# A change to a kernel

A Trainium2 kernel in raw Bass. Each change is traced through the code before it is run; then its result is given, and at the end why.

## The inputs

From the reference program:

~~~python
D_MODEL = 1024
BATCH = 1
SEQ = 512
DEPTH = 2
MIX_WIDTH = D_MODEL
MLA_HEADS = 8
MLA_NOPE_DIM = 64
MLA_ROPE_DIM = 32
MLA_V_DIM = 64
MLA_Q_LORA = 384
MLA_KV_LORA = 256
MLA_WIDTH = MLA_HEADS * MLA_V_DIM
ROPE_THETA = 10000.0
Q_BLOCK = 128
CONV_CH = MIX_WIDTH - MLA_WIDTH
CONV_GROUPS = 8
CONV_K = 31
IN_COLS = MLA_Q_LORA + MLA_KV_LORA + MLA_ROPE_DIM + 2 * CONV_CH
D_FF = 2816
FFN_CONV_K = 3
EPS = 1e-6
N_MIXERS = 2
N_SSD_LAYERS = (DEPTH + 1) // 2
N_HGRN_LAYERS = DEPTH // 2
SSD_EXPAND = 2
SSD_D_INNER = SSD_EXPAND * D_MODEL
SSD_HEAD_DIM = 64
SSD_N_HEADS = SSD_D_INNER // SSD_HEAD_DIM
SSD_N_GROUPS = 4
SSD_HEADS_PER_GROUP = SSD_N_HEADS // SSD_N_GROUPS
SSD_D_STATE = 128
SSD_CONV_WIDTH = 4
SSD_CHUNK = 128
SSD_BC_DIM = SSD_N_GROUPS * SSD_D_STATE
SSD_CONV_DIM = SSD_D_INNER + 2 * SSD_BC_DIM
SSD_IN_DIM = SSD_D_INNER + SSD_CONV_DIM + SSD_N_HEADS
HGRN_EXPAND = 128
HGRN_N_HEADS = D_MODEL // HGRN_EXPAND
HGRN_HEAD_V = D_MODEL // HGRN_N_HEADS
def setup_inputs(seed=0):
    out = dict(first_inputs(seed))
    for name, value in second_inputs(seed + 1).items():
        if name != "x":
            out[name + "_2"] = value
    return out
def setup_inputs(seed=0):
    import zlib
    import numpy as np
    out = dict(_drawn_inputs(seed))
    spreads = {}
    factors = {'g_mix': 8.0,
     'g_q': 8.0,
     'g_kv': 8.0,
     'b_dw_conv': 4.575,
     'g_conv_ln': 8.0,
     'b_conv_ln': 8.0,
     'g_ffn': 4.776,
     'b_dw_ffn': 4.981,
     'g_final': 2.945,
     'ssd_conv_b_2': 6.57,
     'ssd_d_2': 8.0,
     'ssd_norm_w_2': 8.0,
     'hgrn_norm_w_2': 8.0}
    for name, (base, spread) in spreads.items():
        noise = np.random.default_rng([zlib.crc32(name.encode()), seed]).standard_normal(out[name].shape)
        drawn = base * np.exp(spread * noise) if base else spread * noise
        out[name] = __import__('jax').numpy.asarray(drawn.astype(out[name].dtype))
    for name, factor in factors.items():
        out[name] = (out[name] * factor).astype(out[name].dtype)
    return out
~~~

## The kernel

This version passes the check below. Parts that the changes do not touch are left out, as marked.

~~~python
import math
from contextlib import ExitStack
import numpy as np
import concourse.bass as bass
from concourse import mybir
F32 = mybir.dt.float32
F32R = mybir.dt.float32r
I32 = mybir.dt.int32
U8 = mybir.dt.uint8
ALU = mybir.AluOpType
ACT = mybir.ActivationFunctionType
AX = mybir.AxisListType.X
P = 128
S = 512
TT = S // P
D = 1024
KD = D // P
# ... lines 18 to 30 left out
BLK = 8 * P
R = 4
# ... lines 33 to 52 left out
HF = F2 // 2
# ... lines 54 to 95 left out
B_DT = 0
B_G = 1
B_SO = B_G + GROUPS * GB
B_PQ = [B_SO + 2 * KD, 0]
B_ML = [B_PQ[0] + 1, 0]
B_PG = [B_ML[0] + 2 * F2, 0]
B_H = B_PG[0] + 9
B_HO = B_H + 4 * HH
B_PQ[1] = B_HO + KD
B_ML[1] = B_PQ[1] + 1
B_PG[1] = B_ML[1] + 2 * F2
NBLK = NB1 + B_PG[1] + 9
A_IN = 0
A_K = A_IN + W_IN
A_Q = A_K + HEADS // 2
A_WO = A_Q + HEADS
A_UP = A_WO + KD
A_DN = A_UP + 2 * FT
A_ALL = A_DN + KD
X_DT = DEPTH * A_ALL
X_G = X_DT + 1
X_SO = X_G + GROUPS * GB
X_ML = [X_SO + KD, 0]
X_PG = [X_ML[0] + 2 * (HF + KD), 0]
X_H = X_PG[0] + KD
X_HO = X_H + 4 * HH
X_ML[1] = X_HO + KD
X_PG[1] = X_ML[1] + 2 * (HF + KD)
CONV_T = ["B", "C", "x0", "x1", "x2", "x3"]
TILES = [(0, "dt")] + [(0, c) for c in CONV_T]
for _g in range(GROUPS):
    TILES += [(_g, f"z{_t}") for _t in range(GT)]
    if _g + 1 < GROUPS:
        TILES += [(_g + 1, c) for c in CONV_T]
TILE_AT = {k: n for n, k in enumerate(TILES)}
MISC = []
for _g in range(GROUPS):
    MISC += [("bt", _g, 0), ("cb", _g, 0)] + [("xt", _g, c) for c in range(TT)] + [("st", _g, 0)]
    MISC += [("st", _g, 1), ("st", _g, 2)]
    if _g:
# ... lines 136 to 141 stand in the diff
    es = ExitStack()
    with es:
        def sem(name):
            return es.enter_context(nc.semaphore(name))
        top = [16512]
        def at(name, shape, dt=F32, off=None):
            size = int(np.prod(shape[1:])) * mybir.dt.size(dt)
            if off is None:
                off = top[0]
                top[0] += (size + 31) // 32 * 32
            return nc.alloc_sbuf_tensor_at(name, shape, dt, offset=off), off
        w_raw, _ = at("w_raw", [P, R, BLK])
        w_hi, _ = at("w_hi", [P, R, BLK], F32R)
        w_lo, _ = at("w_lo", [P, R, BLK], F32R)
        xres, _ = at("xres", [P, KD, S])
        x_hi, o_xhi = at("x_hi", [P, KD, S], F32R)
        x_lo, o_xlo = at("x_lo", [P, KD, S], F32R)
        ident, _ = at("ident", [P, P])
        ones, _ = at("ones", [P, P])
        rope_cs, o_rope = at("rope_cs", [P, S])
        rstd, _ = at("rstd", [P, S])
        root, o_root = at("root", [P, S])
        ssum, o_ssum = at("ssum", [P, S])
        sq, o_sq = at("sq", [P, 2, S])
        ones_r, o_onr = at("ones_r", [P, P], F32R)
        prm, _ = at("prm", [P, NPRM, 1])
        negmax, _ = at("negmax", [P, 2, TT])
        rowinv, _ = at("rowinv", [P, TT])
        consts, _ = at("consts", [P, 8])
        epsc, turn, eps2 = consts[:, 0:1], consts[:, 1:2], consts[:, 2:3]
        spare = {ACT.Sqrt: consts[:, 4:5], ACT.Silu: consts[:, 5:6], ACT.Exp: consts[:, 6:7]}
        half_mean, _ = at("half_mean", [P, P], F32, o_rope)
        row, _ = at("row", [P, 6, TT], F32, o_rope + 512)
        lbt, o_lbt = at("lbt", [P, 3, HH])
        rowm, _ = at("rowm", [P, 2, TT], F32, o_lbt)
        ecol, _ = at("ecol", [P, 3], F32, o_lbt + 32)
        ebias, _ = at("ebias", [P, 2, 1], F32, o_lbt + 64)
        top[0] = (top[0] + 127) // 128 * 128
        big = top[0]
        v_sb, _ = at("v_sb", [P, TT, HEADS, VW], F32, o_xhi)
# ... lines 182 to 251 left out
        y_parts = ([(y2_hi[:, k, :], y0_lo[:, k, :] if k < 3 else y3_lo[:, 0, :]) for k in range(4)]
                   + [(x_hi[:, k, :], x_lo[:, k, :]) for k in (4, 5, 6, 7, 0, 1, 2, 3)]
# ... lines 254 to 264 left out
        pp_kept = [pp_rest[:, 0, :], pp_rest[:, 1, :], pp_rest[:, 2, :], pf[:, 0, :]]
# ... lines 266 to 269 left out
        o_hi, o_lo = x_hi, x_lo
# ... lines 271 to 288 left out
        ps = [es.enter_context(nc.psum_tensor(f"ps{i}", [P, S], F32)) for i in range(8)]
# ... lines 290 to 296 left out
        acc_ready = sem("acc_ready")
# ... lines 298 to 325 left out
        s_out, out_ready = sem("s_out"), sem("out_ready")
# ... lines 327 to 332 left out
                                                            sem("h_ready"))
        csb_done, csb_read, dec_ready, m_ready = sem("csb_done"), sem("csb_read"), sem("dec_ready"), sem("m_ready")
        yh_done, y_read, yz_ready = sem("yh_done"), sem("y_read"), sem("yz_ready")
        gsum_ready, root2_ready, y_norm, y_hi_ready, y_split = (sem("gsum_ready"), sem("root2_ready"), sem("y_norm"),
                                                               sem("y_hi_ready"), sem("y_split"))
        t_new, mean_done, xc_ready, lsq_ready, lsq_used = (sem("t_new"), sem("mean_done"), sem("xc_ready"), sem("lsq_ready"),
                                                           sem("lsq_used"))
        lnu_ready, ln_ready2, x2_split = sem("lnu_ready"), sem("ln_ready2"), sem("x2_split")
        relu_ready, ahi_ready, a_split = sem("relu_ready"), sem("ahi_ready"), sem("a_split")
        p_round, p_split, pp_done, psg_ready, ple_x, ple_hi = (sem("p_round"), sem("p_split"), sem("pp_done"), sem("psg_ready"),
                                                               sem("ple_x"), sem("ple_hi"))
        pp_moved = sem("pp_moved")
        sk_ready, q0_ready, qk_ready, fch_ready = sem("sk_ready"), sem("q0_ready"), sem("qk_ready"), sem("fch_ready")
        q2_ready, vT_ready, sg2_ready, vt_done, vt_ready = (sem("q2_ready"), sem("vT_ready"), sem("sg2_ready"),
                                                            sem("vt_done"), sem("vt_ready"))
        hd_done, lv_done, pred_done, lv6_ready = sem("hd_done"), sem("lv_done"), sem("pred_done"), sem("lv6_ready")
        off_done, off_ready = sem("off_done"), sem("off_ready")
        inv_ready = sem("inv_ready")
        o2_done, osq_ready, ov_ready, ost_done, o2_ready, ohi_ready, o2_split = (
            sem("o2_done"), sem("osq_ready"), sem("ov_ready"), sem("ost_done"), sem("o2_ready"), sem("ohi_ready"),
            sem("o2_split"))
        block = es.enter_context(nc.Block())
        @block.sync
        def _(sp):
            x_in = xT.rearrange("(t p) s -> p t s", p=P)
            sp.dma_start(wtmp[64:128, :].bitcast(I32), pos_d.to_broadcast([64, S])).then_inc(s_prm, 16)
            sp.dma_start(prm[:, 0:PL, 0], prm_d[:, 0:PL]).then_inc(s_prm, 16)
            sp.dma_start(w_raw[:, 0, :], wts[0]).then_inc(w_loaded[0], 16)
            sp.dma_start(xres[:, 0:4, :], x_in[:, 0:4, :]).then_inc(s_x, 16)
            sp.dma_start(w_raw[:, 1, :], wts[1]).then_inc(w_loaded[1], 16)
            sp.dma_start(xres[:, 4:8, :], x_in[:, 4:8, :]).then_inc(s_p, 16)
            sp.dma_start(prm[:, PL:, 0], prm_d[:, PL:]).then_inc(s_id, 16)
            sp.dma_start(ident[:, :], ident_d).then_inc(s_id, 16)
            for s in range(2, R):
                sp.dma_start(w_raw[:, s, :], wts[s]).then_inc(w_loaded[s], 16)
            with sp.Fori(1, NBLK // R) as i:
                for s in range(R):
                    sp.wait_ge(w_split[s], i)
                    sp.dma_start(w_raw[:, s, :], wts[i * R + s]).then_inc(w_loaded[s], 16)
            for s in range(NBLK % R):
# ... lines 373 to 382 stand in the diff
                s, i = n % R, n // R
                pool.wait_ge(w_loaded[s], i * 16 + 16)
                if i:
                    pool.wait_ge(w_used[s], i + s // (R - 1))
                a, b = slice(0, BLK // 2), slice(BLK // 2, BLK)
                nc.gpsimd.tensor_scalar(w_hi[:, s, a], w_raw[:, s, a], 1.0, 0.0, ALU.mult, ALU.add).then_inc(w_rounded[s], 1)
                nc.gpsimd.tensor_scalar(w_hi[:, s, b], w_raw[:, s, b], 1.0, 0.0, ALU.mult, ALU.add).then_inc(w_rounded[s], 1)
                pool.wait_ge(w_rounded[s], 2 * i + 1)
                nc.gpsimd.tensor_tensor(w_lo[:, s, a], w_raw[:, s, a], w_hi[:, s, a].bitcast(F32), ALU.subtract)
                pool.wait_ge(w_rounded[s], 2 * i + 2)
                nc.gpsimd.tensor_tensor(w_lo[:, s, b], w_raw[:, s, b], w_hi[:, s, b].bitcast(F32), ALU.subtract)
                pool.drain().then_inc(w_split[s], 1)
            def conv_steps(l):
                y1 = yconv[:, POOL_CH, :]
                for a in range(N_ADDS):
                    pool.wait_ge(tap_made, l * CONV_K + a + 2)
                    if a:
                        pool.wait_ge(ptap, l * N_ADDS + a)
                    nc.gpsimd.tensor_tensor(y1, y1, ptmp[:, a % 3, :], ALU.add).then_inc(ptap, 1)
                    yield
            for l in range(DEPTH):
                steps = conv_steps(l)
                for n in range(LBLK):
                    if l == 0 and n == 2:
                        pool.wait_ge(x_split, KD)
                    if n == O_UP + 2:
                        pool.wait_ge(x_split, l * 3 * KD + 2 * KD)
                    split(l * LBLK + n)
                    for _ in range(POOL_TAPS.get(n, 0)):
                        next(steps)
            for n in range(DEPTH * LBLK, NBLK):
                if n == DEPTH * LBLK + B_DT + 4:
                    pool.wait_ge(x_split, DEPTH * 3 * KD + 2 * KD)
                split(n)
        @block.tensor
        def _(pe):
            def block_in(n):
                s = n[1] % R
                pe.wait_ge(w_split[s], n[0] + (n[1] // R + 1))
                return s
            passed = [R - 1]
            def three(out, whi, wlo, xhi, xlo, first, last):
                mm = nc.tensor.matmul(out, whi, xhi, start=first, stop=False)
                if passed:
                    mm.then_inc(w_used[passed.pop(0)], 1)
                mm = nc.tensor.matmul(out, whi, xlo, start=False, stop=False)
                if passed:
                    mm.then_inc(w_used[passed.pop(0)], 1)
                return nc.tensor.matmul(out, wlo, xhi, start=False, stop=last)
# ... lines 432 to 449 left out
            def mixer_stat(l, k):
                pe.wait_ge(sum_ready, l * 6 + (k + 1))
                for tt in range(TT):
                    c = slice(tt * P, (tt + 1) * P)
# ... lines 454 to 471 left out
            with pe.Fori(0, DEPTH) as l:
                lb = l * (LBLK // R)
                entered = {}
                for t, kt in IN_STEPS:
# ... lines 476 to 485 left out
                    mm = three(ps[b][:, :], w_hi[:, s, kt * P:(kt + 1) * P], w_lo[:, s, kt * P:(kt + 1) * P],
                               x_hi[:, kt, :], x_lo[:, kt, :], kt == 0, kt == KD - 1)
# ... lines 488 to 495 left out
                    mm.then_inc(acc_ready, 1)
# ... lines 497 to 506 left out
                for i, b in enumerate(K_BANK):
                    if b < 4:
                        bank(b, l * BU[b] + 1)
                    for kt, s in ((0, s0), (1, s1)):
                        mm = three(ps[b][:, :], w_hi[:, s, i * P:(i + 1) * P], w_lo[:, s, i * P:(i + 1) * P],
                                   kv_hi[:, kt, :], kv_lo[:, kt, :], kt == 0, kt == KKV - 1)
                    mm.then_inc(acc_ready, 1)
                def query(h):
                    bank(0, l * BU[0] + 1)
                    s = block_in((lb, O_UQ + h // 2))
                    for kt in range(KQ):
                        c = (h % 2) * Q_LORA + kt * P
                        mm = three(ps[0][:, :], w_hi[:, s, c:c + P], w_lo[:, s, c:c + P],
                                   cq_hi[:, kt, :], cq_lo[:, kt, :], kt == 0, kt == KQ - 1)
                    mm.then_inc(acc_ready, 1)
                    if h % 2:
                        passed.append(s)
                def values(tt):
# ... lines 525 to 528 left out
                    for kt, s in ((0, s0), (1, s1)):
                        c = slice(tt * P, (tt + 1) * P)
                        mm = three(ps[4 - tt % 2][:, :], kv_hi[:, kt, c], kv_lo[:, kt, c], w_hi[:, s, S:], w_lo[:, s, S:],
# ... lines 532 to 549 left out
                def scores(h, kt):
# ... lines 551 to 561 left out
                    c = slice(kt * P, (kt + 1) * P)
                    out = ps[4 - kt % 2][:, :]
                    three(out, k_hi[:, h, c], k_lo[:, h, c], q_hi[:, h % 2, :], q_lo[:, h % 2, :], True, False)
# ... lines 565 to 615 left out
                def mixed(n, ms, kts):
                    half, m0 = W_O_ORDER[n]
                    for m in ms:
# ... lines 619 to 621 left out
                        for kt in kts:
# ... lines 623 to 628 left out
                            mm = three(ps[b][:, :], w_hi[:, wo[n], c:c + P], w_lo[:, wo[n], c:c + P], yh, yl,
                                       half == 0 and kt == 0, half == 1 and kt == 3)
                        if half:
                            mm.then_inc(acc_ready, 1)
# ... lines 633 to 663 left out
                for j in range(4):
                    bank(j, l * BU[j] + 1)
                    s = block_in((lb, O_UP + j))
                    for kt in range(KD):
# ... lines 668 to 673 left out
                        mm = three(ps[j][:, :], w_hi[:, s, kt * P:(kt + 1) * P], w_lo[:, s, kt * P:(kt + 1) * P],
                                   raw_hi[kt], raw_lo[kt], kt == 0, kt == KD - 1)
                    mm.then_inc(acc_ready, 1)
                    passed.append(s)
                with pe.Fori(1, FT // 2) as i:
                    for j in range(4):
                        pe.wait_ge(acc_free[j], l * BU[j] + i + uses[j])
                        s = block_in((lb + i, O_UP + j))
                        for kt in range(KD):
                            if j == 0:
                                pe.wait_ge(x_split, l * 3 * KD + (2 * KD + kt + 1))
                            mm = three(ps[j][:, :], w_hi[:, s, kt * P:(kt + 1) * P], w_lo[:, s, kt * P:(kt + 1) * P],
                                       x_hi[:, kt, :], x_lo[:, kt, :], kt == 0, kt == KD - 1)
                        mm.then_inc(acc_ready, 1)
# ... lines 688 to 690 left out
                for m in range(KD):
                    b = m % 4
                    bank(b, l * BU[b] + 1)
                    for kt in range(FT):
# ... lines 695 to 699 left out
                        mm = three(ps[b][:, :], w_hi[:, s, c:c + P], w_lo[:, s, c:c + P],
# ... lines 701 to 703 left out
                    mm.then_inc(acc_ready, 1)
# ... lines 705 to 710 left out
            def product(b, more, base, n, parts, first=True, last=True, ready=None, middle=None):
# ... lines 712 to 714 left out
                for kt, (ph, pl) in enumerate(parts):
# ... lines 716 to 719 left out
                    mm = three(ps[b][:, :], w_hi[:, s, kt * P:(kt + 1) * P], w_lo[:, s, kt * P:(kt + 1) * P], ph, pl,
                               first and kt == 0, last and kt == len(parts) - 1)
                if last:
                    mm.then_inc(acc_ready, 1)
                passed.append(s)
            x_parts = [(x_hi[:, kt, :], x_lo[:, kt, :]) for kt in range(KD)]
# ... lines 726 to 750 left out
            def tile_steps(names):
                for name in names:
# ... lines 753 to 755 left out
                    for kt in range(KD):
                        if n == 3:
                            pe.wait_ge(x_split, DEPTH * 3 * KD + KD + kt + 1)
                        mm = three(ps[n % 3][:, :], w_hi[:, s, kt * P:(kt + 1) * P], w_lo[:, s, kt * P:(kt + 1) * P],
                                   x_hi[:, kt, :], x_lo[:, kt, :], kt == 0, kt == KD - 1)
                        if kt == KD - 1:
                            mm.then_inc(acc_ready, 1)
# ... lines 763 to 773 left out
            def head_pair(g, p):
# ... lines 775 to 781 left out
                both = [(r, slice((r % 2) * HD, (r % 2 + 1) * HD)) for r in (2 * p, 2 * p + 1)]
                for tt in range(TT):
                    c = slice(tt * P, (tt + 1) * P)
# ... lines 785 to 795 left out
            def out_steps():
                for m in range(3):
                    bank2(m)
                    s = block_in((Q0, B_SO + m))
                    for kt in range(8):
                        if m == 0:
                            pe.wait_ge(y_split, kt + 1)
                        three(ps[m][:, :], w_hi[:, s, kt * P:(kt + 1) * P], w_lo[:, s, kt * P:(kt + 1) * P], *y_parts[kt],
# ... lines 804 to 815 left out
            for kt in range(KD):
# ... lines 817 to 821 left out
                for j, s in enumerate(first):
                    mm = three(ps[j][:, :], w_hi[:, s, kt * P:(kt + 1) * P], w_lo[:, s, kt * P:(kt + 1) * P],
                               x_hi[:, kt, :], x_lo[:, kt, :], kt == 0, kt == KD - 1)
                    if kt == KD - 1:
                        mm.then_inc(acc_ready, 1)
# ... lines 827 to 899 left out
            for k in (8, 12):
                for m in range(4):
                    if k == 8:
                        slots.append(block_in((Q0, B_SO + 4 + m)))
                    for kt in range(k, k + 4):
# ... lines 905 to 907 left out
                        mm = three(ps[m][:, :], w_hi[:, slots[m], c:c + P], w_lo[:, slots[m], c:c + P], *y_parts[kt],
                                   False, kt == 15)
                    if k == 12:
                        mm.then_inc(acc_ready, 1)
                        passed.append(slots[m])
            for n, (half, m) in list(enumerate(SO_ORDER))[8:]:
                product(m % 4, 0, Q0, B_SO + n, y_parts[8 * half:8 * half + 8], half == 0, half == 1,
                        None, 0 if m == 4 and not half else None)
            def p_products(L):
                pe.wait_ge(p_split, L * KP + KP)
                s = block_in((Q0, B_PQ[L]))
                for b in range(4):
                    bank2(b)
                    for kt in range(KP):
                        c = (b * KP + kt) * P
                        mm = three(ps[b][:, :], w_hi[:, s, c:c + P], w_lo[:, s, c:c + P], p_hi[:, kt, :], p_lo[:, kt, :],
# ... lines 924 to 937 left out
            def together(banks, base, n, waited, k):
# ... lines 939 to 941 left out
                for kt in range(KD):
                    pe.wait_ge(ln_ready2, 2 * k * KD + kt + 1)
                    for b, s in zip(banks, slots):
                        mm = nc.tensor.matmul(ps[b][:, :], w_hi[:, s, kt * P:(kt + 1) * P], x_hi[:, kt, :], start=kt == 0, stop=False)
                        if passed:
                            mm.then_inc(w_used[passed.pop(0)], 1)
                        mm = nc.tensor.matmul(ps[b][:, :], w_lo[:, s, kt * P:(kt + 1) * P], x_hi[:, kt, :], start=False, stop=False)
                        if passed:
                            mm.then_inc(w_used[passed.pop(0)], 1)
                    pe.wait_ge(x2_split, waited + kt + 1)
                    for b, s in zip(banks, slots):
                        mm = nc.tensor.matmul(ps[b][:, :], w_hi[:, s, kt * P:(kt + 1) * P], x_lo[:, kt, :], start=False,
                                              stop=kt == KD - 1)
                        if kt == KD - 1:
                            mm.then_inc(acc_ready, 1)
                            passed.append(s)
            def mlp(L):
                for hf in range(2):
                    before = list(ub)
                    n0 = B_ML[L] + hf * 2 * HF
                    if hf == 0:
                        for b in range(3):
                            bank2(b)
                        together(range(3), Q0, n0, L * 3 * KD, 2 * L)
                        product(3, 0, Q0, n0 + 3, x_parts)
                        for b in range(4):
                            ub[b] = before[b]
                    with pe.Fori(1 - hf, HF // 4) as q:
                        for j in range(4):
                            product(j, q, Q0 + q, n0 + j, x_parts)
                    for b in range(4):
                        ub[b] = before[b] + HF // 4
                    for m in range(KD):
                        for h2 in range(2):
                            product(m % 4, 0, Q0, n0 + HF + 2 * m + h2, a_parts[8 * h2:8 * h2 + 8], h2 == 0, h2 == 1,
                                    (a_split, 2 + (2 * L + hf) * HF + 8 * h2) if m == 0 else None,
                                    2 * L + 1 if hf and m == 4 and h2 == 0 else None)
                row_sums(2 * L + 1)
            GX, GP = [0, 1, 3, 4], [6, 7, 2, 6]
            def gate(L):
                def side(mm4, s):
                    for kt in range(KP):
                        c = (mm4 * KP + kt) * P
                        mm = three(ps[GP[mm4]][:, :], w_hi[:, s, c:c + P], w_lo[:, s, c:c + P], p_hi[:, kt, :], p_lo[:, kt, :],
                                   kt == 0, kt == KP - 1)
# ... lines 987 to 996 stand in the diff
                side(0, s)
                row_factors(2 * L + 1)
                for mm4 in (1, 2):
                    bank2(mm4)
                    side(mm4, s)
                pe.wait_ge(p_round, (L + 1) * (KP + 1))
                side(3, s)
                passed.append(s)
                bank2(3)
                together(GX[:3], Q0, B_PG[L] + 1, L * 3 * KD + KD, 2 * L + 1)
                gated(3)
                for m in range(4, KD):
                    bank2(m % 4)
                    gated(m)
            mlp(0)
            gate(0)
            def projecting(h):
                for j in range(4):
                    bank2(j)
                    s = block_in((Q0, B_H + 4 * h + j))
                    for kt in range(KD):
                        if h == 0 and j == 0:
                            pe.wait_ge(x2_split, 2 * KD + kt + 1)
                        mm = three(ps[j][:, :], w_hi[:, s, kt * P:(kt + 1) * P], w_lo[:, s, kt * P:(kt + 1) * P],
                                   xg_hi[:, kt, :], xg_lo[:, kt, :], kt == 0, kt == KD - 1)
                        if kt == KD - 1:
                            mm.then_inc(acc_ready, 1)
                            passed.append(s)
                        yield
            def projecting_out():
                slots = []
                for kt in range(HH):
                    pe.wait_ge(o2_split, kt + 1)
                    for j in range(3):
                        if kt == 0:
                            bank2(j)
                            slots.append(block_in((Q0, B_HO + j)))
                        s = slots[j]
                        mm = three(ps[j][:, :], w_hi[:, s, kt * P:(kt + 1) * P], w_lo[:, s, kt * P:(kt + 1) * P],
                                   o_hi[:, kt, :], o_lo[:, kt, :], kt == 0, kt == HH - 1)
                        if kt == HH - 1:
                            mm.then_inc(acc_ready, 1)
# ... lines 1039 to 1045 left out
            def recurrence(h, ahead):
# ... lines 1047 to 1052 left out
                for c in range(0, S, P):
                    for r in (0, P // 2):
                        n = slice(c + r, c + r + P // 2)
                        mm = nc.tensor.matmul(ps[6][r:r + P // 2, n], K[:, n], qT[:, n], start=True, stop=True)
                mm.then_inc(hd_done, 1)
                for v in range(DIAG):
# ... lines 1059 to 1066 left out
                    for c in range(0, S, P):
                        for r in (0, P // 2):
                            n = slice(c + r, c + r + P // 2)
# ... lines 1070 to 1103 left out
                for lt in range(TT):
                    c = slice(lt * P, (lt + 1) * P)
# ... lines 1106 to 1131 left out
        def _(act):
            def rounded(m, gain):
                nc.scalar.activation(x_hi[:, m, :], xres[:, m, :], ACT.Identity, bias=0.0, scale=gain).then_inc(x_round, 1)
# ... lines 1135 to 1145 left out
            for m in range(2):
                nc.scalar.activation(sq[:, m, :], xres[:, m, :], ACT.Square).then_inc(x_sq, 1)
# ... lines 1148 to 1153 left out
            for m in range(2, KD):
                square(m, m, xres[:, m, :])
            act.wait_ge(s_id, 32)
            with act.Fori(0, DEPTH) as l:
# ... lines 1158 to 1164 left out
                def taken(t, dst, gain, i, n):
                    act.wait_ge(acc_ready, l * A_ALL + (A_IN + t + 1))
# ... lines 1167 to 1172 left out
                def sigmoid(c):
                    act.wait_ge(gate_ready, l * CT + (c + 1))
                    nc.scalar.activation(sg_sb[:, :], g_sb[:, :], ACT.Sigmoid).then_inc(sig_ready, 1)
# ... lines 1176 to 1205 left out
                for h in range(HEADS):
                    r0 = (h % 2) * 64
                    act.wait_ge(acc_ready, l * A_ALL + (A_K + h // 2 + 1))
# ... lines 1209 to 1279 left out
                for m in range(KD):
                    act.wait_ge(x_new, l * 2 * KD + (m + 1))
                    nc.scalar.activation(raw_hi[m], xres[:, m, :], ACT.Identity, bias=0.0,
                                         scale=prm[:, pc + (L_GF + m), :]).then_inc(x_round, 1)
                    square(m, lq + (KKV + KQ + CT + m), xres[:, m, :])
                sqrt(ps[4], 4, D, epsc[:, :])
                table(ACT.Silu)
                def up_in(i):
                    for z in range(2):
                        if i < 2:
                            act.wait_ge(raw_scaled, l * 4 + (2 * i + z + 1))
                        else:
                            act.wait_ge(acc_ready, l * A_ALL + (A_UP + 2 * i + z + 1))
# ... lines 1293 to 1298 left out
                for m in range(KD):
                    act.wait_ge(xn_ready, l * KD + (m + 1))
                    nc.scalar.activation(x_hi[:, m, :], xn[:, m % 2, :], ACT.Copy).then_inc(x_round, 1)
# ... lines 1302 to 1314 left out
                for m in range(KD):
                    act.wait_ge(x_new, l * 2 * KD + (KD + m + 1))
                    rounded(m, prm[:, l * KD + (GN + KD + m), :])
                    square(m, lq + (KKV + KQ + CT + KD + m), xres[:, m, :])
# ... lines 1319 to 1323 left out
            for m in range(KD):
# ... lines 1325 to 1327 left out
                else:
                    act.wait_ge(acc_ready, X_DT + 3)
                AC.activation(x_hi[:, m, :], xres[:, m, :], ACT.Copy).then_inc(x_round, 1)
# ... lines 1331 to 1334 left out
            def tile_in(name):
# ... lines 1336 to 1338 left out
                else:
                    act.wait_ge(acc_ready, X_DT + n + 1)
# ... lines 1341 to 1459 left out
            def layer_norm(k):
                for m in range(KD):
# ... lines 1462 to 1464 left out
                    AC.activation(sq[:, m % 2, :], xres[:, m, :], ACT.Square).then_inc(lsq_ready, 1)
                def keep(b):
                    act.wait_ge(pp_done, k // 2 * KD + b + 1)
                    act.wait_ge(p_split, k // 2 * KP + KP)
                    AC.activation(pp_kept[b], ps[b][:, :], ACT.Copy).then_inc(pp_moved, 1)
                    act.drain().then_inc(acc_free[b], 1)
                if k % 2 == 0:
                    keep(0)
                act.wait_ge(lnu_ready, k * (KD + 1) + 1)
                AC.activation(ps[4][:, TT:2 * TT], row[:, 2, :], ACT.Sqrt, bias=eps2[:, :]).then_inc(root2_ready, 1)
                if k % 2:
                    act.wait_ge(pp_done, k // 2 * KD + 5)
                    AC.activation(rl[:, 0, :], ps[6][:, :], ACT.Copy).then_inc(p_round, 1)
                else:
                    keep(1)
                    keep(2)
                for m in range(KD):
                    act.wait_ge(lnu_ready, k * (KD + 1) + m + 2)
                    b = prm[:, C_LB + k * KD + m, :]
                    AC.activation(x_hi[:, m, :], xres[:, m, :], ACT.Identity, bias=b).then_inc(ln_ready2, 1)
                    if m == 1 and k % 2 == 0:
                        keep(3)
                for m in range(KD):
                    act.wait_ge(x2_split, (k + k // 2) * KD + m + 1)
                    AC.activation(xres[:, m, :], xres[:, m, :], ACT.Identity,
                                  bias=prm[:, C_LB + k * KD + m, :]).then_inc(ln_ready2, 1)
            def mlp(L):
                for hf in range(2):
                    with act.Fori(0, HF // 4) as q:
                        for j in range(4):
                            n = (2 * L + hf) * HF + j
                            act.wait_ge(acc_ready, q * 4 + (X_ML[L] + hf * (HF + KD) + j + 1))
                            act.wait_ge(a_split, q * 4 + (n + 1))
                            AC.activation(rl[:, j % 2, :], ps[j][:, :], ACT.Relu).then_inc(relu_ready, 1)
                            act.wait_ge(relu_ready, q * 4 + (n + 1))
                            AC.activation(a_hi[:, q * 4 + j, :], rl[:, j % 2, :], ACT.Square).then_inc(ahi_ready, 1)
            def gated_round(m):
                act.wait_ge(ple_x, m + 1)
                AC.activation(xg_hi[:, m, :], ps[GX[m % 4]][:, :], ACT.Copy).then_inc(ple_hi, 1)
            def gated_back(m):
                act.wait_ge(x2_split, 2 * KD + m + 1)
# ... lines 1506 to 1513 stand in the diff
                    AC.activation(sgp[:, m % 2, :] if 0 < m < 4 else ps[GX[m % 4]][:, :], ps[GX[m % 4]][:, :],
                                  ACT.Sigmoid).then_inc(psg_ready, 1)
                    if L == 0 and m:
                        gated_round(m - 1)
                    if L == 0 and m >= 2:
                        gated_back(m - 2)
                if L == 0:
# ... lines 1521 to 1526 stand in the diff
            gate(0)
            AC.dma_start(lev[:, :, :], lev_d).then_inc(s_id, 16)
            p_load(1)
            act.wait_ge(small_dve, 9)
            AC.activation(lbt[:, 0, :], lbt[:, 0, :], ACT.Exp).then_inc(small_act, 1)
            p_rounded(1)
            def forget(h):
                act.wait_ge(acc_ready, X_H + 4 * h + 1)
                if h:
                    act.wait_ge(fch_ready, h)
                AC.activation(sk[:, :], ps[0][:, :], ACT.Sigmoid, scale=-1.0).then_inc(sk_ready, 1)
            def query(h):
                act.wait_ge(acc_ready, X_H + 4 * h + 2)
                if h:
                    act.wait_ge(hd_done, h)
                AC.activation(qT[:, :], ps[1][:, :], ACT.Copy).then_inc(q2_ready, 1)
            def out_round(h):
                act.wait_ge(o2_ready, h + 1)
                AC.activation(o_hi[:, h, :], ov[:, :], ACT.Copy).then_inc(ohi_ready, 1)
            def recurrence(h):
                act.wait_ge(acc_ready, X_H + 4 * h + 3)
                if h:
                    act.wait_ge(vt_done, h)
                AC.activation(vT[:, :], ps[2][:, :], ACT.Copy).then_inc(vT_ready, 1)
                act.drain().then_inc(acc_free[2], 1)
                act.wait_ge(acc_ready, X_H + 4 * h + 4)
                AC.activation(sgh[:, h % 2, :], ps[3][:, :], ACT.Silu).then_inc(sg2_ready, 1)
                act.drain().then_inc(acc_free[3], 1)
                act.wait_ge(vt_done, h + 1)
                AC.activation(vt[:, :, :], ps[7][:, :].rearrange("p (t v) -> p t v", t=TT), ACT.Copy).then_inc(vt_ready, 1)
                if h:
                    out_round(h - 1)
                if h + 1 < HH:
                    forget(h + 1)
                    query(h + 1)
                act.wait_ge(lv_done, 8 * h + 7)
                act.wait_ge(pred_done, h * DIAG + DIAG)
                AC.activation(dg[0:P // 2, :, P // 2:], ps[4][0:P // 2, :].rearrange("p (t q) -> p t q", t=TT)[:, :, P // 2:],
                              ACT.Copy).then_inc(lv6_ready, 1)
                act.wait_ge(off_done, h * 2 + 2)
# ... lines 1567 to 1590 left out
        def _(dve):
            V = nc.vector
            def split_x(m, n, gain):
                dve.wait_ge(x_round, n + 1)
                V.scalar_tensor_tensor(x_lo[:, m, :], xres[:, m, :], gain, x_hi[:, m, :].bitcast(F32), ALU.mult,
# ... lines 1596 to 1628 left out
            r = slice(64, 128)
# ... lines 1630 to 1668 left out
            with dve.Fori(0, DEPTH) as l:
# ... lines 1670 to 1672 left out
                def acc(i):
                    dve.wait_ge(acc_ready, la + (i + 1))
# ... lines 1675 to 1888 left out
                def residual(m, b, index, n, gain, sqn, sums, total=ssum):
                    acc(index)
                    ins = V.tensor_tensor(xres[:, m, :], ps[b][:, :], xres[:, m, :], ALU.add)
# ... lines 1892 to 1896 left out
                def mixed_in(m):
                    b = W_O_BANK[m]
                    acc(A_WO + m)
                    V.tensor_tensor(xres[:, m, :], ps[b][:, :], xres[:, m, :], ALU.add).then_inc(x_new, 1)
# ... lines 1901 to 1903 left out
                for m in range(KD):
# ... lines 1905 to 1907 left out
                    V.scalar_tensor_tensor(raw_lo[m], xres[:, m, :], prm[:, pc + (L_GF + m), :], raw_hi[m].bitcast(F32),
# ... lines 1909 to 1912 left out
                def normal(m):
                    if m >= 2:
                        dve.wait_ge(x_split, l * 3 * KD + (2 * KD + m - 1))
                    V.scalar_tensor_tensor(xn[:, m % 2, :], xres[:, m, :], prm[:, pc + (L_GF + m), :], ps[4][:, :],
                                           ALU.mult, ALU.mult).then_inc(xn_ready, 1)
                def normal_split(m):
                    dve.wait_ge(x_round, l * 3 * KD + (2 * KD + m + 1))
                    V.tensor_tensor(x_lo[:, m, :], xn[:, m % 2, :], x_hi[:, m, :].bitcast(F32), ALU.subtract).then_inc(x_split, 1)
# ... lines 1921 to 1983 left out
            def normal_last(m):
                V.scalar_tensor_tensor(xres[:, m, :], xres[:, m, :], prm[:, GN + 2 * KD + m, :], ps[4][:, :], ALU.mult,
                                       ALU.mult).then_inc(xn_ready, 1)
            def normal_low(m):
                dve.wait_ge(x_round, (DEPTH * 3 + 1) * KD + m + 1)
                V.tensor_tensor(x_lo[:, m, :], xres[:, m, :], x_hi[:, m, :].bitcast(F32), ALU.subtract).then_inc(x_split, 1)
            def raw_factor_last(n):
                dve.wait_ge(acc_ready, X_DT + n + 1)
# ... lines 1992 to 2003 left out
            dve.wait_ge(acc_ready, X_DT + 1)
# ... lines 2005 to 2171 left out
            def add_to(m, index, scale):
                dve.wait_ge(acc_ready, index + m + 1)
                V.scalar_tensor_tensor(xres[:, m, :], xres[:, m, :], scale, ps[m % 4][:, :], ALU.mult, ALU.add)
                dve.drain().then_inc(acc_free[m % 4], 1)
            def add_centred(k, index, scale):
                H = KD // 2
                for m in range(H):
                    add_to(m, index, scale)
                    if m == 0:
                        V.tensor_copy(ps[5][:, :], xres[:, 0, :])
                    elif m < H - 1:
                        V.tensor_tensor(ps[5][:, :], ps[5][:, :], xres[:, m, :], ALU.add)
                    else:
                        V.tensor_tensor(ssum[:, :], ps[5][:, :], xres[:, m, :], ALU.add).then_inc(t_new, 1)
                dve.wait_ge(mean_done, 5 * k + 1)
                for m in range(H, KD):
                    V.scalar_tensor_tensor(xres[:, m, :], xres[:, m, :], scale, ps[4][:, :], ALU.mult, ALU.subtract)
                for m in range(H):
                    V.tensor_tensor(xres[:, m, :], xres[:, m, :], ps[4][:, :], ALU.subtract).then_inc(xc_ready, 1)
                dve.drain()
                def add_in(m):
                    ins = V.tensor_tensor(ssum[:, :] if m == KD - 1 else ps[6][:, :], ps[6][:, :] if m > 1 else xres[:, 0, :],
                                          xres[:, m, :], ALU.add)
# ... lines 2195 to 2205 left out
                for m in range(H, KD):
                    dve.wait_ge(acc_ready, index + m + 1)
                    V.tensor_tensor(xres[:, m, :], xres[:, m, :], ps[m % 4][:, :], ALU.add).then_inc(xc_ready, 1)
# ... lines 2209 to 2211 left out
            def layer_norm(k):
# ... lines 2213 to 2224 left out
                def scaled(m):
                    V.scalar_tensor_tensor(xres[:, m, :], xres[:, m, :], prm[:, C_LG + k * KD + m, :], ps[4][:, :], ALU.mult, ALU.mult)
                def low(m):
                    dve.wait_ge(ln_ready2, k * 2 * KD + m + 1)
                    V.scalar_tensor_tensor(x_lo[:, m, :], xres[:, m, :], prm[:, C_LB + k * KD + m, :],
                                           x_hi[:, m, :].bitcast(F32), ALU.add, ALU.subtract).then_inc(x2_split, 1)
                dve.wait_ge(mean_done, 5 * k + 4)
                scaled(0)
                dve.wait_ge(mean_done, 5 * k + 5)
                for m in range(KD):
                    dve.drain()
                    V.scalar_tensor_tensor(xres[:, m, :], ps[5][:, :], prm[:, C_LG + k * KD + m, :], xres[:, m, :], ALU.mult,
                                           ALU.add).then_inc(lnu_ready, 1)
                    if m:
                        low(m - 1)
                    if m + 1 < KD:
                        scaled(m + 1)
                low(KD - 1)
            def mlp(L):
                for hf in range(2):
                    dve.drain()
                    with dve.Fori(0, HF // 4) as q:
                        for j in range(4):
                            n = (2 * L + hf) * HF + j
                            dve.wait_ge(relu_ready, q * 4 + (n + 1))
                            V.tensor_tensor(sqf[:, j % 2, :], rl[:, j % 2, :], rl[:, j % 2, :], ALU.mult).then_inc(acc_free[j], 1)
                            dve.drain()
                            dve.wait_ge(ahi_ready, q * 4 + (n + 1))
                            V.tensor_tensor(a_lo[:, q * 4 + j, :], sqf[:, j % 2, :], a_hi[:, q * 4 + j, :].bitcast(F32),
                                            ALU.subtract).then_inc(a_split, 1)
                    dve.wait_ge(ln_ready2, (2 * L + 1) * 2 * KD)
                    if hf == 0:
                        for m in range(KD):
                            add_to(m, X_ML[L] + HF, ALPHA)
                    else:
                        add_centred(2 * L + 1, X_ML[L] + HF + KD + HF, 1.0)
            def gated_rest(m):
                dve.wait_ge(ple_hi, m + 1)
                V.tensor_tensor(xg_lo[:, m, :], ps[GX[m % 4]][:, :], xg_hi[:, m, :].bitcast(F32), ALU.subtract).then_inc(x2_split, 1)
            GX, GP = [0, 1, 3, 4], [None, 7, 2, 6]
# ... lines 2265 to 2271 stand in the diff
                    gx = ps[GX[m % 4]][:, :]
                    if m < 4:
                        dve.wait_ge(pp_done, L * KD + 4 + m + 1)
                        if m:
                            V.tensor_tensor(gx, sgp[:, m % 2, :], ps[GP[m]][:, :], ALU.mult)
                        else:
                            V.tensor_tensor(gx, gx, rl[:, 0, :], ALU.mult)
                    else:
                        dve.wait_ge(pp_moved, L * 4 + m - 3)
                        V.tensor_tensor(gx, gx, pp_kept[m - 4], ALU.mult)
                    dve.drain()
                    if L == 0:
                        V.tensor_tensor(gx, gx, xres[:, m, :], ALU.add).then_inc(ple_x, 1)
                        if m:
                            gated_rest(m - 1)
                    else:
                        V.tensor_tensor(xres[:, m, :], gx, xres[:, m, :], ALU.add).then_inc(out_ready, 1)
                        dve.drain().then_inc(ple_x, 1)
# ... lines 2290 to 2295 stand in the diff
            layer_norm(1)
            gate(0)
            V.tensor_tensor(lbt[:, 0, :], prm[:, C_LOW:C_LOW + HH, 0], prm[:, C_LOW:C_LOW + HH, 0], ALU.subtract).then_inc(small_dve, 1)
            dve.wait_ge(small_act, 7)
            V.reciprocal(lbt[:, 1, :], lbt[:, 0, :])
            dve.drain()
            V.tensor_tensor(lbt[:, 0, :], lbt[:, 0, :], lbt[:, 1, :], ALU.mult)
            dve.drain()
            V.tensor_tensor(lbt[:, 1, :], lbt[:, 0, :], lbt[:, 0, :], ALU.subtract)
            dve.drain()
            V.tensor_scalar(lbt[:, 2, :], lbt[:, 1, :], -1.0, 1.0, ALU.mult, ALU.add)
            dve.drain()
            V.tensor_scalar(lbt[:, 0, :], lbt[:, 2, :], -1.0, None, ALU.mult)
            dve.wait_ge(s_id, 64)
            dve.drain()
            def halves(t, v):
                x = t.rearrange("p (n two m) -> p n two m", two=2, m=1 << v)
                return x[:, :, 0, :], x[:, :, 1, :]
            def decays(h, v):
                d = fch[:, h % 2, FOFF[v]:FOFF[v + 1]].rearrange("p (n two) -> p n two", two=2)
                return d[:, :, 0], d[:, :, 1]
            def prepare(h):
                dve.wait_ge(sk_ready, h + 1)
                V.tensor_scalar(kw[:, h % 2, :], sk[:, :], lbt[:, 2, h:h + 1], None, ALU.mult).then_inc(acc_free[0], 1)
                V.tensor_scalar(fch[:, h % 2, 0:S], sk[:, :], lbt[:, 0, h:h + 1], 1.0, ALU.mult, ALU.add).then_inc(fch_ready, 1)
                dve.wait_ge(q2_ready, h + 1)
                dve.drain()
                V.tensor_tensor(qw[:, h % 2, :], ps[1][:, :], fch[:, h % 2, 0:S], ALU.mult).then_inc(q0_ready, 1)
            def chain(h, v):
                even, odd = decays(h, v)
                dve.drain()
                return V.tensor_tensor(fch[:, h % 2, FOFF[v + 1]:FOFF[v + 2]], even, odd, ALU.mult)
            def widen(h, v):
                even, odd = decays(h, v)
                klo, kup = halves(kw[:, h % 2, :], v)
                qlo, qup = halves(qw[:, h % 2, :], v)
                n, m = S >> (v + 1), 1 << v
                dve.wait_ge(lv_done, 8 * h + v + 1)
                V.tensor_tensor(qup, qup, even.unsqueeze(2).to_broadcast([P, n, m]), ALU.mult)
# ... lines 2335 to 2362 left out
            def recurrence(h):
# ... lines 2364 to 2370 left out
                for r in (slice(0, P // 2), slice(P // 2, P)):
# ... lines 2372 to 2428 left out
def lay_out(ins):
# ... lines 2430 to 2480 left out
    for l in range(DEPTH):
# ... lines 2482 to 2487 left out
        for hf in range(2):
            c = slice(hf * HF * P, (hf + 1) * HF * P)
# ... lines 2490 to 2539 left out
~~~

## The check

Each version is built for the chip and then run in the instruction-level simulator with its race detector on. The run must end, and the outputs must be finite and agree with the reference within bounds. A version can fail by a data race, a semaphore race, a deadlock, NaN or inf, wrong values, a read of memory that it has not written, or a refusal by the build. The simulator fills memory that was never written with NaN and refuses most reads of bytes that still belong to an earlier tile.

## Change 1, to the kernel above

~~~diff
--- before.py
+++ after.py
@@ -136,6 +136,8 @@
         MISC.append(("sum", _g - 1, 0))
 MISC.append(("sum", GROUPS - 1, 0))
 MISC_AT = {k: n for n, k in enumerate(MISC)}
+COL_HALVES = [slice(0, S // 2), slice(S // 2, S)]
+HALF_BANK = [4, 2]
 LAST_SHARES = [[0, 0, 4, 4], [4, 2, 4, 4], [2, 0, 0, 0]]
 SO_ORDER = [(half, m) for m0 in (0, 4) for half in range(2) for m in range(m0, m0 + 4)]
 def program(nc, xT, wts, prm_d, pos_d, ident_d, tri_d, lev_d, pT, out):
@@ -373,10 +375,13 @@
                 sp.wait_ge(w_split[s], NBLK // R)
                 sp.dma_start(w_raw[:, s, :], wts[NBLK // R * R + s]).then_inc(w_loaded[s], 16)
             x_out = out.rearrange("(t p) s -> p t s", p=P)
-            for m in range(KD):
+            for m in range(KD - 1):
                 sp.wait_ge(out_ready, m + 1)
                 sp.dma_start(x_out[:, m, :], xres[:, m, :]).then_inc(s_out, 16)
-            sp.wait_ge(s_out, KD * 16)
+            for i, c in enumerate(COL_HALVES):
+                sp.wait_ge(out_ready, KD + i)
+                sp.dma_start(x_out[:, KD - 1, c], xres[:, KD - 1, c]).then_inc(s_out, 16)
+            sp.wait_ge(s_out, (KD + 1) * 16)
         @block.gpsimd
         def _(pool):
             def split(n):
@@ -987,10 +992,12 @@
                     mm.then_inc(pp_done, 1)
                 def gated(m):
                     s = block_in((Q0, B_PG[L] + 1 + m))
-                    for kt in range(KD):
-                        mm = three(ps[GX[m % 4]][:, :], w_hi[:, s, kt * P:(kt + 1) * P], w_lo[:, s, kt * P:(kt + 1) * P],
-                                   x_hi[:, kt, :], x_lo[:, kt, :], kt == 0, kt == KD - 1)
-                    mm.then_inc(acc_ready, 1)
+                    halved = L == 1 and m == KD - 1
+                    for b, c in zip(HALF_BANK, COL_HALVES) if halved else [(GX[m % 4], slice(0, S))]:
+                        for kt in range(KD):
+                            mm = three(ps[b][:, c], w_hi[:, s, kt * P:(kt + 1) * P], w_lo[:, s, kt * P:(kt + 1) * P],
+                                       x_hi[:, kt, c], x_lo[:, kt, c], kt == 0, kt == KD - 1)
+                        mm.then_inc(acc_ready, 1)
                     passed.append(s)
                 s = block_in((Q0, B_PG[L]))
                 bank2(0)
@@ -1506,8 +1513,13 @@
                 AC.activation(xres[:, m, :], ps[GX[m % 4]][:, :], ACT.Copy)
                 act.drain().then_inc(acc_free[m % 4], 1)
             GX = [0, 1, 3, 4]
+            def last_sigmoid():
+                for i, c in enumerate(COL_HALVES):
+                    act.wait_ge(acc_ready, X_PG[1] + KD + i)
+                    gx = ps[HALF_BANK[i]][:, c]
+                    AC.activation(gx, gx, ACT.Sigmoid).then_inc(psg_ready, 1)
             def gate(L):
-                for m in range(KD):
+                for m in range(KD if L == 0 else KD - 1):
                     act.wait_ge(acc_ready, X_PG[L] + m + 1)
                     if L * KD + m >= 2:
                         act.wait_ge(ple_x, L * KD + m - 1)
@@ -1521,6 +1533,8 @@
                     gated_round(KD - 1)
                     gated_back(KD - 2)
                     gated_back(KD - 1)
+                else:
+                    last_sigmoid()
             layer_norm(0)
             mlp(0)
             layer_norm(1)
@@ -2265,7 +2279,7 @@
             def gate(L):
                 dve.drain()
                 dve.wait_ge(ln_ready2, (2 * L + 2) * 2 * KD)
-                for m in range(KD):
+                for m in range(KD if L == 0 else KD - 1):
                     dve.wait_ge(psg_ready, L * KD + m + 1)
                     if m == 0:
                         dve.wait_ge(p_round, (L + 1) * (KP + 1))
@@ -2290,6 +2304,17 @@
                         dve.drain().then_inc(acc_free[m % 4], 1)
                 if L == 0:
                     gated_rest(KD - 1)
+                else:
+                    last_gate()
+            def last_gate():
+                m = KD - 1
+                dve.wait_ge(pp_moved, 4 + m - 3)
+                for i, c in enumerate(COL_HALVES):
+                    dve.wait_ge(psg_ready, KD + m + 1 + i)
+                    gx = ps[HALF_BANK[i]][:, c]
+                    V.tensor_tensor(gx, gx, pp_kept[m - 4][:, c], ALU.mult)
+                    dve.drain()
+                    V.tensor_tensor(xres[:, m, c], gx, xres[:, m, c], ALU.add).then_inc(out_ready, 1)
             add_centred(0, X_SO, ALPHA)
             layer_norm(0)
             mlp(0)
~~~

### Trace

1. The hunks in order.
- Constants: `COL_HALVES` = columns 0:256 and 256:512, `HALF_BANK = [4, 2]`.
- SP: the store of tile 7 splits in two. It waits for `out_ready` 8 and 9, and the final wait is `s_out` 144.
- PE `gated(m)`: for L = 1, m = 7 there are two groups, `ps[4][:, 0:256]` and `ps[2][:, 256:512]`, each incrementing `acc_ready`.
- ACT: `last_sigmoid` replaces trip m = 7 of `gate(1)` and works in place in banks 4 and 2.
- DVE: `last_gate` replaces trip m = 7 of `gate(1)`. It touches `pp_moved`, `psg_ready`, `out_ready`, `pp_kept[3]` and `xres[:, 7]`.

2. Counts, with KD = 8.
- `acc_ready`: trip m waits `X_PG[1] + m + 1`, so m = 6 is +7. The halves bring +8 and +9, and ACT waits `X_PG[1] + KD + i` = +8, +9. `X_PG[1]` is the last X constant, so no later index shifts.
- `psg_ready`: 8 come from `gate(0)` and 7 from `gate(1)`, giving 15. The halves bring 16 and 17, and DVE waits `KD + m + 1 + i` = 16, 17.
- `out_ready`: 7, then 8 and 9, against SP's `KD + i` = 8, 9.
- `s_out`: 7 + 2 = 9 DMAs × 16 = 144 = `(KD + 1) * 16`. Only the full total is waited for.
- `pp_moved`: `4 + m - 3` = 8 equals the old `L * 4 + m - 3`.
No wait can stay unmet.

3. Waits lost with the removed trips.
- ACT's m = 7 trip waited `ple_x` ≥ 8 + 7 − 1 = 14, the end of DVE trip m = 5. For m ≥ 4 the sigmoid writes `ps[GX[m % 4]]` in place and not `sgp`, so this wait guarded no SBUF buffer at m = 7.
- DVE's m = 7 trip incremented `ple_x` to 16 and `acc_free[3]`. The highest remaining ACT wait on `ple_x` is 13, at m = 6.
- `bank2(3)` before `gated(7)` needs the increment of trip m = 3, which stays. No printed line waits for the increment of m = 7.

4. Bank 4, half 0. `gated(7)` follows `bank2(7 % 4)` = `bank2(3)`, and `GX[3]` = 4. The last users of bank 4 are ACT's sigmoid of m = 3 and DVE's trip m = 3, which ends with `dve.drain().then_inc(acc_free[m % 4], 1)`. The body of `bank2` is left out; the printed loop `pe.wait_ge(acc_free[j], ...)` shows the semaphore family. The guard on bank 4 is unchanged.

5. Bank 2, half 1: who touched it last? `GP = [6, 7, 2, 6]`, so `side(2, s)` writes `ps[2]` in `gate(1)`. DVE reads it in trip m = 2: `V.tensor_tensor(gx, sgp[:, m % 2, :], ps[GP[m]][:, :], ALU.mult)`. `GX = [0, 1, 3, 4]` never names bank 2, so that read is the last one.

6. Is the new matmul into `ps[2]` ordered after that read? PE runs `bank2(0)`, `gated(4)`, `bank2(1)`, `gated(5)`, `bank2(2)`, `gated(6)`, `bank2(3)`, `gated(7)`.
- `bank2(2)` before `gated(6)` must guard `ps[GX[2]]` = `ps[3]`, last used by DVE trip m = 2. It is therefore met by the `acc_free[2]` increment on the drain that ends trip m = 2.
- The Trainium skill, PSUM page, states that a drain waits for the engine to go fully idle, so the increment follows the read of `ps[2]`.
- `bank2(3)` before `gated(7)` is met by the drain of the later trip m = 3, which covers the read again.
The write-after-read on bank 2 is closed by these two waits.

7. Does the count behind `bank2(2)` belong to trip m = 2? In `gate(1)` PE calls `bank2(0)`, then `bank2(1)`, `bank2(2)` and `bank2(3)` once each before the first four gated products. These take the releases of the last MLP products. The second round, m = 4..7, takes the releases of DVE trips 0..3. The condition above the drain in DVE's hunk is not printed. The drain sits at the depth of the L = 1 branch, and for L = 0 ACT's `gated_back` gives the release, so each trip has one releaser. The pairing holds.

8. Earlier ACT use of bank 2. `keep(2)` reads `ps[2]` in `layer_norm(2)` and drains onto `acc_free[2]`. That lies before the MLP's uses of bank 2 and before `side(2)`, which `bank2(mm4)` guards. Nothing of it is open at m = 7.

9. Collisions while the halves overlap.
- ACT starts on `ps[4][:, 0:256]` at `acc_ready` +8, while PE writes `ps[2]`: different banks.
- DVE starts on bank 4 at `psg_ready` 16, after ACT's instruction there has completed.
- ACT on bank 2 waits +9, carried by the last matmul of that group. Matmuls complete in program order on TensorE, so the group has finished.
- DVE on bank 2 waits 17. DVE trips 4, 5 and 6 use banks 0, 1 and 3.
No two engines share a bank at once.

10. Accumulation and written bytes. `three(..., kt == 0, kt == KD - 1)` gives `start=True` on the first matmul of each half, in separate banks, so neither group clears the other's bits. ACT and DVE read only the columns `c` just written. Shapes are `[128, 256]` for the output and the moving operand. The output at column 256 starts at byte 1024 and ends at 2048, inside the bank.

11. The weight slot. `block_in` is called once and `passed.append(s)` follows both halves. The pending release from `gated(6)` is popped by the first matmul of half 0, as before. This is the last block (`NBLK = NB1 + B_PG[1] + 9`), so no refill follows in that slot.

12. DVE neighbours in `last_gate`.
- The multiply has two inputs, `gx` in PSUM and `pp_kept[3][:, c]`. `pp_kept[3]` is `pf[:, 0, :]`, written whole by `keep(3)` and covered by `pp_moved` 8. One PSUM tensor input is what the Trainium skill allows VectorE, and the write is fp32.
- `dve.drain()` separates the multiply from the add that reads `gx`.
- No drain follows the add of half 0. The next instruction writes `ps[2][:, 256:512]` and reads `pp_kept`, while the add reads bank 4 and writes `xres[:, 7, 0:256]`: no common bytes.
- `xres[:, 7]` was last written by ACT, and `dve.wait_ge(ln_ready2, (2 * L + 2) * 2 * KD)` at the head of `gate` covers that.
- `last_gate` is defined after `gate` but before `gate(1)` is called.

13. The stores. The DMA of half 0 reads `xres[:, 7, 0:256]` after `out_ready` 8, while DVE's second add writes columns 256:512, which are disjoint bytes. Each row is a contiguous run of 1 KiB over 128 partitions. The destinations `x_out[:, 7, c]` do not overlap. `out_ready` is incremented only by DVE adds, on a FIFO queue, so 8 and 9 each have one meaning.

14. Values. Each half computes the same sigmoid × kept + residual on its own columns, with matching slices of `x_hi`, `x_lo`, `pp_kept` and `xres`.

15. Weighing. No fault was found in counts, shapes, operands or values. The riskiest new access is PE's write into `ps[2][:, 256:512]`, which has no wait of its own. It is closed by `bank2(m % 4)` at m = 6 and m = 7, met by `dve.drain().then_inc(acc_free[m % 4], 1)` after trip m = 2 read `ps[GP[2]]`. The remaining doubt is the unprinted body of `bank2` and the unprinted line above that drain. The forecast is a pass.

Verdict before the run: it passes the check (chance of passing: 88 in 100).

### Result

The version passed the check. It also gave the right result on a Trainium2 chip.

## Why change 1 passed

A near version failed with a data race:

~~~text
PsumBankConflict: PSUM bank conflict (core 0): Activation READ(ps4) and the earlier PE WRITE(ps4) both use PSUM bank 4, partitions 0-31, and nothing orders them: the earlier instruction is PE instruction #12178 and engine Activation is only synchronized with PE instructions through #12159.
Prior Instruction I-13835 :  PE Matmult out=[dt.float32@ps4_set+256:[[512, 128], [1, 256]]] in=[dt.float32r@x_hi_53_set+3328:[[4096, 128], [1, 256]], dt.float32r@w_hi_50_set+768:[[4096, 128], [1, 128]]] start_tensor_calc=False stop_tensor_calc=False tile_size=(128, 128) tile_position=(0, 0) 
[cut]
~~~

From that version to this one:

~~~diff
--- before.py
+++ after.py
@@ -138,4 +138,5 @@
 MISC_AT = {k: n for n, k in enumerate(MISC)}
 COL_HALVES = [slice(0, S // 2), slice(S // 2, S)]
+HALF_BANK = [4, 2]
 LAST_SHARES = [[0, 0, 4, 4], [4, 2, 4, 4], [2, 0, 0, 0]]
 SO_ORDER = [(half, m) for m0 in (0, 4) for half in range(2) for m in range(m0, m0 + 4)]
@@ -992,7 +993,8 @@
                 def gated(m):
                     s = block_in((Q0, B_PG[L] + 1 + m))
-                    for c in COL_HALVES if L == 1 and m == KD - 1 else [slice(0, S)]:
+                    halved = L == 1 and m == KD - 1
+                    for b, c in zip(HALF_BANK, COL_HALVES) if halved else [(GX[m % 4], slice(0, S))]:
                         for kt in range(KD):
-                            mm = three(ps[GX[m % 4]][:, c], w_hi[:, s, kt * P:(kt + 1) * P], w_lo[:, s, kt * P:(kt + 1) * P],
+                            mm = three(ps[b][:, c], w_hi[:, s, kt * P:(kt + 1) * P], w_lo[:, s, kt * P:(kt + 1) * P],
                                        x_hi[:, kt, c], x_lo[:, kt, c], kt == 0, kt == KD - 1)
                         mm.then_inc(acc_ready, 1)
@@ -1515,5 +1517,5 @@
                 for i, c in enumerate(COL_HALVES):
                     act.wait_ge(acc_ready, X_PG[1] + KD + i)
-                    gx = ps[GX[(KD - 1) % 4]][:, c]
+                    gx = ps[HALF_BANK[i]][:, c]
                     AC.activation(gx, gx, ACT.Sigmoid).then_inc(psg_ready, 1)
             def gate(L):
@@ -2310,5 +2312,5 @@
                 for i, c in enumerate(COL_HALVES):
                     dve.wait_ge(psg_ready, KD + m + 1 + i)
-                    gx = ps[GX[m % 4]][:, c]
+                    gx = ps[HALF_BANK[i]][:, c]
                     V.tensor_tensor(gx, gx, pp_kept[m - 4][:, c], ALU.mult)
                     dve.drain()
~~~

The split lets ACT start on half 0 while PE still computes half 1, so the two halves must lie in different banks. `HALF_BANK = [4, 2]` does that. The rule comes from the Trainium skill, "PSUM — Partial Sum Buffer": two engines on one bank and quadrant collide even at disjoint columns. The message applies the same rule.

The near version wrote both halves to `ps[GX[m % 4]][:, c]`, which is `ps[4]` for m = 7. ACT's first sigmoid waits only `X_PG[1] + KD + i` with i = 0, the end of half 0. The message names I-13835, a matmul with output `ps4_set+256`, so half 1. ACT was synchronized through #12159 and the conflicting matmul is #12178, 19 later, within the 24 matmuls of a half (8 × 3). The ACT read is likely the first sigmoid of `last_sigmoid`. On a chip this collides when the two overlap (not run).

In the passing version the same matmuls write `ps[2]` while ACT and DVE work in `ps[4]`. ACT enters bank 2 only at i = 1.

Bank 2 is free by then. Its last printed reader is DVE trip m = 2 through `ps[GP[m]]`, followed by `dve.drain().then_inc(acc_free[m % 4], 1)`, which `bank2(m % 4)` at m = 6 takes.

The trace in hindsight. One remark is false: step 7, and step 15 after it, call the line or condition above DVE's `acc_free` drain unprinted. The kernel prints it: line 2289, `dve.drain().then_inc(ple_x, 1)`, in the `else:` of `if L == 0:`, stands directly above the drain, which is line 2290. That drain therefore runs for L = 1 only, so the pairing that step 7 concludes stands. Step 9 decided it, with half 0 in bank 4 while PE writes bank 2; steps 5 to 7 closed the reuse of bank 2. The counts of step 2 recount: +8 and +9, 16 and 17, 8 and 9, 144.

Steps 4, 6 and 7 rested on the left-out body of `bank2`. Step 12 took the shape of `pf` from left-out lines. The pass settles those doubts for the race detector.

Step 15 ranked the reuse of bank 2 as the riskiest access. The near version broke at the overlap of step 9, which step 15 did not name as a risk.

To carry over. When a PSUM tile is split into column halves so that ACT or DVE can start on the first while PE writes the second, check that the halves lie in different banks, since disjoint columns of one bank and quadrant still collide. Then find the last reader of the borrowed bank and the wait on PE that follows it.
